# A change to a kernel

A Trainium2 kernel in Tile for eight cores. Each change is traced through the code before it is run; then its result is given, and at the end why.

## The inputs

From the reference program:

~~~python
D_MODEL = 1024
BATCH = 1
SEQ = 1024
DEPTH = 2
CTX_LEN = 256
GRID_W = 64
HGRN_HEADS = 8
HGRN_HEAD_DIM = D_MODEL // HGRN_HEADS
CHUNK = 64
CONV_WIDTH = 3
FFN_HIDDEN = ((8 * D_MODEL + 3 * 256 - 1) // (3 * 256)) * 256
N_HGRN_LAYERS = (DEPTH + 1) // 2
N_CONV_LAYERS = DEPTH // 2
N_MOD = 6
EPS = 1e-6
F_FLOOR = 1e-6
kernel_name = "hybrid_hgrn2_shortconv_dit_trunk"
_drawn_inputs = setup_float32
def setup_float32(seed: int = 0) -> dict:
    key = jax.random.key(0)
    ks = jax.random.split(key, 16)
    d = D_MODEL
    def nrm(k, shape, scale):
        return scale * jax.random.normal(k, shape, jnp.float32)
    return {
        "x": nrm(ks[0], (BATCH, SEQ, d), 1.0),
        "c": nrm(ks[1], (BATCH, d), 1.0),
        "ctx": nrm(ks[2], (BATCH, CTX_LEN, d), 1.0),
        "c_ctx": nrm(ks[3], (d,), 1.0),
        "ada_w": nrm(ks[4], (DEPTH, d, N_MOD * d), 0.5 * d ** -0.5),
        "ada_b": nrm(ks[5], (DEPTH, N_MOD * d), 0.01),
        "norm_w": 1.0 + nrm(ks[6], (DEPTH, 4, d), 0.05),
        "hgrn_w_in": nrm(ks[7], (N_HGRN_LAYERS, d, 5 * d), d ** -0.5),
        "hgrn_w_out": nrm(ks[8], (N_HGRN_LAYERS, d, d), d ** -0.5),
        "hgrn_gnorm": 1.0 + nrm(ks[9], (N_HGRN_LAYERS, HGRN_HEAD_DIM), 0.05),
        "hgrn_lb": 1.0 + nrm(ks[10], (N_HGRN_LAYERS, HGRN_HEADS * HGRN_HEAD_DIM), 0.5),
        "conv_w_in": nrm(ks[11], (N_CONV_LAYERS, d, 3 * d), d ** -0.5),
        "conv_w": nrm(ks[12], (N_CONV_LAYERS, CONV_WIDTH, d), CONV_WIDTH ** -0.5),
        "conv_w_out": nrm(ks[13], (N_CONV_LAYERS, d, d), d ** -0.5),
        "ffn_w_in": nrm(ks[14], (DEPTH, d, 2 * FFN_HIDDEN), d ** -0.5),
        "ffn_w_out": nrm(ks[15], (DEPTH, FFN_HIDDEN, d), FFN_HIDDEN ** -0.5),
    }
def setup_float32(seed=0):
    import zlib
    import numpy as np
    out = dict(_drawn_inputs(seed))
    spreads = {}
    factors = {'ctx': 37.297, 'c_ctx': 26.881, 'hgrn_gnorm': 8.731}
    for name, (base, spread) in spreads.items():
        noise = np.random.default_rng([zlib.crc32(name.encode()), seed]).standard_normal(out[name].shape)
        drawn = base * np.exp(spread * noise) if base else spread * noise
        out[name] = __import__('jax').numpy.asarray(drawn.astype(out[name].dtype))
    for name, factor in factors.items():
        out[name] = (out[name] * factor).astype(out[name].dtype)
    return out
def setup_inputs():
    return {k: jnp.asarray(v).astype(jnp.bfloat16) for k, v in setup_float32(0).items()}
~~~

## The kernel

This version passes the check below. Parts that the changes do not touch are left out, as marked.

~~~python
import numpy as np
import ml_dtypes
import concourse.bass as bass
import concourse.tile as tile
from concourse import mybir
from concourse.libnrt import PhysicalAddress, get_dma_mask_from_physical
A = mybir.AluOpType
AF = mybir.ActivationFunctionType
F32 = mybir.dt.float32
BF = mybir.dt.bfloat16
I32 = mybir.dt.int32
U8 = mybir.dt.uint8
ALL = [list(range(8))]
PSUM = bass.MemoryType.PSUM
EPS = 1e-6
def input_shard_spec():
    return {
        "ffn_w_out": (None, "hbm", None),
        "conv_w_out": (None, "hbm", None),
        "conv_w": (None, None, "hbm"),
    }
# ... lines 22 to 35 stand in the diff
    pc = tc.alloc_tile_pool(name="pc", bufs=1)
    pH = tc.alloc_tile_pool(name="pH", bufs=1, side="right")
    pA = tc.alloc_tile_pool(name="pA", bufs=1, side="right")
    a2a = pc.tile([128, 8, 128], BF, name="a2a")
# ... lines 40 to 55 stand in the diff
                me = arm.pa
                peer = PhysicalAddress(me.node_id, me.rid, me.pnc ^ 1)
                m = get_dma_mask_from_physical(me.phys, peer.phys)
                cc.remote_dma(dst, src, remote_sem=s, pid=peer.pnc, routing_id=peer.rid, dma_engine_mask=m)
            cc.wait_inc(s, 16, acquire=[acq])
        def newton(pool, ss, shape, n, tag):
            m = pool.tile(shape, F32, name=tag + "m", tag=tag + "m")
# ... lines 63 to 70 stand in the diff
                V.scalar_tensor_tensor(y[:], t[:], 1.5, y[:], A.add, A.mult)
# ... lines 72 to 113 stand in the diff
            if q < 2:
                dma(t[:], adaw[0][:, :, bass.ds(pid * 512 + 2048 + 256 * q, 256)])
# ... lines 116 to 121 stand in the diff
        ACT.activation(csig[:], tp[:, 0:16], AF.Sigmoid)
        scT = pA.tile([128, 2, 8], BF, name="scT")
        V.tensor_tensor(scT[:].rearrange("p a b -> p (a b)"), tp[:, 0:16], csig[:], A.mult)
        mp = mmt()
        for blk in range(2):
            for j in range(8):
                PE.matmul(mp[:, blk * 2:blk * 2 + 2], ada0[:, j, blk * 128:(blk + 1) * 128], scT[:, :, j],
                          start=(j == 0), stop=(j == 7))
        m1 = pA.tile([128, 2, 2], F32, name="m1")
        V.tensor_copy(m1[:].rearrange("p a b -> p (a b)"), mp[:, 0:4])
# ... lines 132 to 224 stand in the diff
                w = adc[blk // 2][:, j, (blk % 2) * 128:(blk % 2) * 128 + 128]
                PE.matmul(mp[:, blk:blk + 1], w, scT[:, 0, j:j + 1], start=(j == 0), stop=(j == 7))
        m2 = pH.tile([128, 10], F32, name="m2")
        V.tensor_copy(m2[:], mp[:, 0:10])
        s = cc.sems[next(semi)]
        inc = cc.remote_dma_broadcast_einops(G2[:], m2[:], remote_sem=s, repeat="R p a -> S p R a")
        cc.wait_inc(s, inc, acquire=[G2[:]])
        mL0 = pc.tile([128, 4, 8], F32, name="mL0")
        mL1 = pc.tile([128, 6, 8], F32, name="mL1")
        V.tensor_tensor(mL0[:].rearrange("p a b -> p (a b)").rearrange("p (r k) -> p r k", r=8), G2[:, :, 0:4],
                        ab[:, 16:48].rearrange("p (r k) -> p r k", r=8), A.add)
        V.tensor_tensor(mL1[:].rearrange("p a b -> p (a b)").rearrange("p (r k) -> p r k", r=8), G2[:, :, 4:10],
                        ab[:, 48:96].rearrange("p (r k) -> p r k", r=8), A.add)
# ... lines 238 to 242 left out
        for k, (g, n1, n2, sc, sh) in enumerate(spec):
            gw = pc.tile([128, 8], F32, name=f"gw{k}")
            V.tensor_tensor(gw[:], g, n1, A.mult)
            av = None
            if n2 is not None:
                av = pc.tile([128, 8], F32, name=f"av{k}")
                V.scalar_tensor_tensor(av[:], sc, 1.0, n2, A.add, A.mult)
            seq.append((gw, av, sh))
        xres = pc.tile([128, 8, 128], F32, name="xres")
        tp = tpt()
        for j in range(8):
            PE.transpose(tp[:, j * 128:(j + 1) * 128], xown[:, j * 128:(j + 1) * 128], ident[:])
# ... lines 255 to 358 stand in the diff
        ps.release()
        pH.release()
        pD = tc.alloc_tile_pool(name="pD", bufs=1, side="right", reuse_waits="tile")
        ps = tc.alloc_tile_pool(name="ps2", bufs=1, space=PSUM)
# ... lines 363 to 391 stand in the diff
                V.tensor_tensor(xo[:], xr, yg[:], A.add)
                tp = ps.tile([64, 1024], BF, name="tpf", tag="st", bufs=2)
                for j in range(8):
                    PE.transpose(tp[:, j * 128:(j + 1) * 128], xo[:, j, :], ident[:])
                xf = pD.tile([64, 1024], BF, name=f"xf{h}")
                ACT.activation(xf[:], tp[:], AF.Copy)
                s = cc.sems[next(semi)]
                inc = cc.remote_dma_broadcast_einops(fin[h][:], xf[:], remote_sem=s, repeat="R p f -> S p R f")
                cc.wait_inc(s, inc, acquire=[fin[h][:]])
                dma(outs[0][0].rearrange("(r h p) f -> h p r f", h=2, p=64)[h], fin[h][:])
# ... lines 402 to 420 stand in the diff
            for i in range(11):
                p = ps.tile([128, 2, 128], F32, name="f1", tag="f1", bufs=2)
                for g in range(2):
                    for j in range(8):
                        PE.matmul(p[:, g, :].rearrange("p (a b) -> p a b", a=2), win_t[j // 4][:, j % 4, g, i * 128:(i + 1) * 128],
                                  hc[:, :, j, :], start=(j == 0), stop=(j == 7))
# ... lines 427 to 438 stand in the diff
            V.memset(u[:], 0.0)
            us.append(u)
        def conv(h, stage):
            hc = hcs[stage][h]
            at = pD.tile([128, 4, 128], BF, name="ac", tag="ac", bufs=2)
            for i in range(4):
                p = ps.tile([128, 3, 2, 64], F32, name="f1", tag="f1", bufs=2)
                for g in range(3):
                    for j in range(8):
                        PE.matmul(p[:, g], cwin[:, j, g, i * 128:(i + 1) * 128],
                                  hc[:, :, j, :], start=(j == 0), stop=(j == 7))
                cs = pD.tile([128, 2, 64], F32, name="cs", tag="cs", bufs=2)
                ACT.activation(cs[:], p[:, 1], AF.Copy)
                u = us[i % 2]
                V.tensor_tensor(u[:, :, 1:65], cs[:], p[:, 2], A.mult)
                t = pD.tile([128, 2, 64], F32, name="ctmp", tag="ctmp", bufs=2)
                ACT.activation(t[:], u[:, :, 0:64], AF.Copy, scale=cvw[:, 0, i:i + 1])
# ... lines 456 to 489 stand in the diff
    pdr.release()
    pc.release()
~~~

## The check

Each version is built for the chip and then run in the instruction-level simulator with its race detector on. The run must end, and the outputs must be finite and agree with the reference within bounds. A version can fail by a data race, a semaphore race, a deadlock, NaN or inf, wrong values, a read of memory that it has not written, or a refusal by the build. The simulator fills memory that was never written with NaN and refuses most reads of bytes that still belong to an earlier tile. Tile gives a tile its slot at its first write; tiles of one tag take their slots in the order in which the code first writes them, while other ready work may be reordered; a deadlock over slots is found when the kernel is built. The race detector takes semaphore waits and drains, with what follows from them, as order. Queue order serves between TensorE's matmuls and transposes, except in the row-tile case below; on another engine it does not order a compute instruction's write after an earlier compute instruction's read, whatever the distance. It also counts as data races, when nothing orders them, two engines on one PSUM bank and 32-partition quadrant, reads included; two matmuls from different row tiles of one tiling mode into one bank and quadrant; and two Pool instructions in which different Q7 cores both read or both write the same 16 partitions, the cores being counted from each operand's start partition. A wait on an engine's compute instruction covers its earlier compute instructions. Most reads of SBUF or PSUM bytes last written under another tensor's name are refused, padding included.

## Change 1, to the kernel above

~~~diff
--- before.py
+++ after.py
@@ -22,14 +22,15 @@
 def kernel(tc, ins, outs):
     nc = tc.nc
     ident_np = np.eye(128, dtype=ml_dtypes.bfloat16)
-    mask_np = np.zeros((128, 7, 128), np.uint8)
-    ii = np.arange(128)
-    for l in range(7):
+    ii, tt = np.arange(128)[:, None] % 32, np.arange(256)[None, :] % 32
+    mask_np = np.zeros((128, 5, 256), np.uint8)
+    for l in range(5):
         b = 1 << l
-        mask_np[:, l, :] = ((ii[:, None] // (2 * b) == ii[None, :] // (2 * b))
-                            & (ii[:, None] // b != ii[None, :] // b))
+        mask_np[:, l, :] = (ii // (2 * b) == tt // (2 * b)) & (ii // b != tt // b)
+    dmask_np = (ii == tt).astype(ml_dtypes.bfloat16)
     ident_d = nc.inline_tensor(ident_np, "ident_c")
     mask_d = nc.inline_tensor(mask_np, "mask_c")
+    dmask_d = nc.inline_tensor(dmask_np, "dmask_c")
     pid = nc.sync.partition_id()
     par = pid % 2
     V, ACT, PE, PL = nc.vector, nc.scalar, nc.tensor, nc.gpsimd
@@ -40,16 +41,18 @@
     G1 = pc.tile([128, 8, 2, 2], F32, name="G1")
     G2 = pc.tile([128, 8, 10], F32, name="G2")
     hcs = [[pc.tile([128, 2, 8, 64], BF, name=f"hc{s}{h}") for h in range(2)] for s in range(3)]
-    yrs = [[pc.tile([128, 8, 64], BF, name=f"yr{s}{h}") for h in range(2)] for s in range(3)]
+    yrs = [[[pc.tile([128, 4, 64], BF, name=f"yr{s}{h}{k}") for k in range(2)] for h in range(2)] for s in range(3)]
+    hx = [pA.tile([128, 8, 4, 160], BF, name=f"hx{k}") for k in range(2)]
     pdr = tc.alloc_tile_pool(name="pdr", bufs=1, space=bass.MemoryType.DRAM)
     fin = [pdr.tile([64, 8, 1024], BF, name=f"fin{h}") for h in range(2)]
-    shared = [a2a[:], G1[:], G2[:]] + [t[:, 1] for p in hcs for t in p] + [t[:] for p in yrs for t in p] + [t[:] for t in fin]
+    shared = [a2a[:], G1[:], G2[:], hx[0][:], hx[1][:]] + [t[:, 1] for p in hcs for t in p] + [t[:] for p in yrs for q in p for t in q] + [t[:] for t in fin]
     ident = pc.tile([128, 128], BF, name="ident")
-    mask = pH.tile([128, 7, 128], U8, name="mask")
+    mask = pH.tile([128, 5, 256], U8, name="mask")
+    dmask = pH.tile([128, 256], BF, name="dmask")
     ones = pc.tile([128, 128], BF, name="ones")
     V.memset(ones[:], 1.0)
-    with tc.collective(replica_groups=ALL, shared_outs=shared, sems=20) as cc:
-        semi = iter(range(20))
+    with tc.collective(replica_groups=ALL, shared_outs=shared, sems=30) as cc:
+        semi = iter(range(30))
         def p2p(dst, src, acq):
             s = cc.sems[next(semi)]
             for arm in tc.SwitchCoreId([mybir.EngineType.Pool], n=128):
@@ -63,8 +66,7 @@
             V.tensor_scalar(m[:], ss, 1.0 / n, EPS, A.mult, A.add)
             t = pool.tile(shape, F32, name=tag + "t", tag=tag + "t")
             y = pool.tile(shape, F32, name=tag + "y", tag=tag + "y")
-            V.tensor_scalar(t[:].bitcast(I32), m[:].bitcast(I32), 1, None, A.logical_shift_right)
-            V.tensor_scalar(y[:].bitcast(I32), t[:].bitcast(I32), -1, 0x5f3759df, A.mult, A.add)
+            V.tensor_scalar(y[:].bitcast(I32), m[:].bitcast(I32), -0.5, 0x5f3759df, A.mult, A.add)
             for _ in range(2):
                 V.scalar_tensor_tensor(t[:], y[:], -0.5, y[:], A.mult, A.mult)
                 V.tensor_tensor(t[:], t[:], m[:], A.mult)
@@ -72,42 +74,48 @@
             return y
         ps = tc.alloc_tile_pool(name="ps1", bufs=1, space=PSUM)
         def mmt():
-            return ps.tile([128, 512], F32, name="mm", tag="mm", bufs=4)
+            return ps.tile([128, 512], F32, name="mm", tag="mm", bufs=3)
+        def sct(n=64):
+            return ps.tile([128, 8, n], F32, name="sc", tag="sc", bufs=2)
         def tpt():
-            return ps.tile([128, 1024], BF, name="tp", tag="tp", bufs=2)
-        dma = nc.sync.dma_start
+            return ps.tile([128, 1024], BF, name="tp", tag="tp", bufs=3)
+        DEPTH = 3
+        issued = []
+        def dma(out, in_):
+            i = nc.sync.dma_start(out, in_)
+            i = getattr(i, "ins", i)
+            if len(issued) >= DEPTH:
+                tc.add_manual_dep(i, issued[-DEPTH].name, mybir.DependencyInfo(
+                    mybir.DependencyClass.Sync, mybir.DependencyReason.DATA), reason="pace")
+            issued.append(i)
+        pdma = nc.gpsimd.dma_start
+        sdma = nc.sync.dma_start
         cr = pA.tile([16, 128], BF, name="cr")
-        dma(cr[0:8, :], ins["c"][0].rearrange("(j p) -> j p", p=128))
-        dma(cr[8:16, :], ins["c_ctx"][:].rearrange("(j p) -> j p", p=128))
-        dma(ident[:], ident_d[:, :])
+        sdma(cr[0:8, :], ins["c"][0].rearrange("(j p) -> j p", p=128))
+        sdma(cr[8:16, :], ins["c_ctx"][:].rearrange("(j p) -> j p", p=128))
+        xown = pH.tile([128, 1024], BF, name="xown")
+        sdma(xown[:], ins["x"][0, bass.ds(pid * 128, 128), :])
         ada0 = pA.tile([128, 8, 256], BF, name="ada0")
         adaw = [ins["ada_w"][l].rearrange("(j p) f -> p j f", p=128) for l in range(2)]
-        dma(ada0[:], adaw[0][:, :, bass.ds(pid * 256, 256)])
-        xts = []
-        for i in range(2):
-            t = pA.tile([128, 1024], BF, name=f"ct{i}")
-            dma(t[:], ins["ctx"][0, i * 128:(i + 1) * 128, :])
-            xts.append(t)
-        for i in range(8):
-            t = pA.tile([128, 1024], BF, name=f"xt{i}")
-            dma(t[:], ins["x"][0, i * 128:(i + 1) * 128, :])
-            xts.append(t)
+        sdma(ada0[:], adaw[0][:, :, bass.ds(pid * 256, 256)])
+        cown = pA.tile([32, 1024], BF, name="cown")
+        sdma(cown[:], ins["ctx"][0, bass.ds(pid * 32, 32), :])
+        pdma(ident[:], ident_d[:, :])
         nwr = pA.tile([64, 128], BF, name="nwr")
-        dma(nwr[:], ins["norm_w"].rearrange("l n (j p) -> (l n j) p", p=128))
+        pdma(nwr[:], ins["norm_w"].rearrange("l n (j p) -> (l n j) p", p=128))
         abr = pA.tile([96, 128], BF, name="abr")
-        dma(abr[:], ins["ada_b"].rearrange("l (j p) -> (l j) p", p=128))
+        pdma(abr[:], ins["ada_b"].rearrange("l (j p) -> (l j) p", p=128))
+        W = [pA.tile([128, 8, 128], BF, name=f"W{t}") for t in range(5)]
+        win = ins["hgrn_w_in"][0].rearrange("(j p) f -> p j f", p=128)
+        for t in (2, 0, 3):
+            dma(W[t][:], win[:, :, bass.ds(t * 1024 + pid * 128, 128)])
         cvr = pA.tile([13, 128], BF, name="cvr")
-        dma(cvr[0:12, :], ins["conv_w"][0].rearrange("w (j p) -> (w j) p", p=128))
-        dma(cvr[12:13, :], ins["hgrn_gnorm"][:, :])
-        W = pA.tile([128, 8, 5, 128], BF, name="W")
-        win = ins["hgrn_w_in"][0].rearrange("(j p) f -> p j f", p=128)
-        for t in (2, 3, 0, 1, 4):
-            dma(W[:, :, t, :], win[:, :, bass.ds(t * 1024 + pid * 128, 128)])
-        dma(mask[:], mask_d[:, :, :])
-        xown = pH.tile([128, 1024], BF, name="xown")
-        dma(xown[:], ins["x"][0, bass.ds(pid * 128, 128), :])
-        wout = pc.tile([128, 8, 1024], BF, name="wout", tag="wout")
-        dma(wout[:], ins["hgrn_w_out"][0].rearrange("(j p) f -> p j f", p=128))
+        pdma(cvr[0:12, :], ins["conv_w"][0].rearrange("w (j p) -> (w j) p", p=128))
+        pdma(cvr[12:13, :], ins["hgrn_gnorm"][:, :])
+        pdma(mask[:], mask_d[:, :, :])
+        pdma(dmask[:], dmask_d[:, :])
+        for t in (1, 4):
+            dma(W[t][:], win[:, :, bass.ds(t * 1024 + pid * 128, 128)])
         adc = []
         for q in range(5):
             t = pA.tile([128, 8, 256], BF, name=f"adc{q}", tag="adc", bufs=2)
@@ -116,6 +124,24 @@
             else:
                 dma(t[:], adaw[1][:, :, bass.ds(pid * 768 + 256 * (q - 2), 256)])
             adc.append(t)
+        wout = pc.tile([128, 8, 1024], BF, name="wout", tag="wout")
+        wo_d = ins["hgrn_w_out"][0].rearrange("(j p) f -> p j f", p=128)
+        for q in range(4):
+            dma(wout[:, 2 * q:2 * q + 2, :], wo_d[:, 2 * q:2 * q + 2, :])
+        def fin_load(l, q, pool, tag):
+            t = pool.tile([128, 4, 2, 1408], BF, name=f"fi{l}{q}", tag=tag)
+            w = ins["ffn_w_in"][l].rearrange("(j p) f -> p j f", p=128)
+            for j in range(4):
+                for g in range(2):
+                    dma(t[:, j, g, :], w[:, 4 * q + j, bass.ds(par * 1408 + g * 2816, 1408)])
+            return t
+        def ffn_out_load(l, pool, tag):
+            t = pool.tile([128, 11, 1024], BF, name=f"fo{l}", tag=tag)
+            w = ins["ffn_w_out"][l].rearrange("(j p) f -> p j f", p=128)
+            for k in range(0, 11, 2):
+                dma(t[:, k:min(11, k + 2), :], w[:, k:min(11, k + 2), :])
+            return t
+        f0in = [fin_load(0, q, pc, f"fA{q}") for q in range(2)]
         tp = tpt()
         PE.transpose(tp[:, 0:16], cr[:, :], ident[0:16, 0:16])
         csig = pA.tile([128, 16], F32, name="csig")
@@ -132,93 +158,204 @@
         s = cc.sems[next(semi)]
         inc = cc.remote_dma_broadcast_einops(G1[:], m1[:], remote_sem=s, repeat="R p a b -> S p R a b")
         cc.wait_inc(s, inc, acquire=[G1[:]])
+        ssx = pA.tile([128, 2], F32, name="ssx")
+        V.memset(ssx[:], 1.0)
+        junk = pA.tile([128, 1024], BF, name="junk")
+        junk2 = pA.tile([32, 1024], BF, name="junk2")
+        ACT.activation(junk[:], xown[:], AF.Square, accum_out=ssx[:, 0:1])
+        V.scalar_tensor_tensor(junk2[:], cown[:], 1.0, cown[:], A.mult, A.mult, accum_out=ssx[0:32, 1:2])
+        r = newton(pA, ssx[:], [128, 2], 1024.0, "nx")
+        xn = pA.tile([128, 1024], BF, name="xn")
+        V.tensor_scalar(xn[:], xown[:], r[:, 0:1], None, A.mult)
+        cn = pA.tile([32, 1024], BF, name="cn")
+        V.tensor_scalar(cn[:], cown[:], r[0:32, 1:2], None, A.mult)
         tp = tpt()
         PE.transpose(tp[:, 0:64], nwr[:, :], ident[0:64, 0:64])
         PE.transpose(tp[:, 64:160], abr[:, :], ident[0:96, 0:96])
-        PE.transpose(tp[:, 160:173], cvr[:, :], ident[0:13, 0:13])
-        cst = pc.tile([128, 173], F32, name="cst")
-        V.tensor_copy(cst[:], tp[:, 0:173])
+        cst = pc.tile([128, 160], F32, name="cst")
+        V.tensor_copy(cst[:], tp[:, 0:160])
         nw = cst[:, 0:64].rearrange("p (l n j) -> p l n j", l=2, n=4)
         ab = cst[:, 64:160]
-        cvw = cst[:, 160:172].rearrange("p (w j) -> p w j", w=3)
-        gn = cst[:, 172:173]
         mod1 = pH.tile([128, 2, 16], F32, name="mod1")
         aS = pH.tile([128, 2, 8], F32, name="aS")
         for c in range(2):
             V.tensor_tensor(mod1[:, c, :], G1[:].rearrange("p r a b -> p (r a) b")[:, :, c], ab[:, 0:16], A.add)
             V.scalar_tensor_tensor(aS[:, c, :], mod1[:, c, 8:16], 1.0, nw[:, 0, 0, :], A.add, A.mult)
-        ssx = pA.tile([128, 10], F32, name="ssx")
-        junk = pA.tile([128, 1024], BF, name="junk")
-        junk2 = pA.tile([128, 1024], BF, name="junk2")
-        rsx = []
-        for g0, g1 in ((0, 2), (2, 6), (6, 10)):
-            for i in range(g0, g1):
-                if i % 2 == 0:
-                    ACT.activation(junk[:], xts[i][:], AF.Square, accum_out=ssx[:, i:i + 1])
-                else:
-                    V.scalar_tensor_tensor(junk2[:], xts[i][:], 1.0, xts[i][:], A.mult, A.mult,
-                                           accum_out=ssx[:, i:i + 1])
-            r = newton(pA, ssx[:, g0:g1], [128, g1 - g0], 1024.0, f"nx{g0}")
-            for i in range(g0, g1):
-                V.tensor_scalar(xts[i][:], xts[i][:], r[:, i - g0:i - g0 + 1], None, A.mult)
-        hT = pA.tile([128, 8, 1280], BF, name="hT")
-        def evac(k, dst, src, a, sh):
-            if k % 2 == 0:
-                ACT.activation(dst, src, AF.Identity, bias=sh, scale=a)
-            else:
-                V.tensor_scalar(dst, src, a, sh, A.mult, A.add)
-        for jg in range(2):
-            tp = tpt()
+        ho = [pA.tile([128, 4, 160], BF, name=f"ho{k}") for k in range(2)]
+        tx = tpt()
+        tcx = tpt()
+        for j in range(8):
+            PE.transpose(tx[:, j * 128:(j + 1) * 128], xn[:, j * 128:(j + 1) * 128], ident[:])
+            PE.transpose(tcx[:, j * 32:(j + 1) * 32], cn[:, j * 128:(j + 1) * 128], ident[0:32, 0:32])
+        for k in range(2):
             for j4 in range(4):
-                j = jg * 4 + j4
-                for i in range(2):
-                    PE.transpose(tp[:, j4 * 256 + i * 128:j4 * 256 + i * 128 + 128], xts[i][:, j * 128:(j + 1) * 128], ident[:])
-            for j4 in range(4):
-                j = jg * 4 + j4
-                evac(j, hT[:, j, 0:256], tp[:, j4 * 256:(j4 + 1) * 256], aS[:, 1, j:j + 1], mod1[:, 1, j:j + 1])
-        for j in range(8):
-            tp = tpt()
-            for i in range(8):
-                PE.transpose(tp[:, i * 128:(i + 1) * 128], xts[2 + i][:, j * 128:(j + 1) * 128], ident[:])
-            evac(j, hT[:, j, 256:1280], tp[:], aS[:, 0, j:j + 1], mod1[:, 0, j:j + 1])
+                j = 4 * k + j4
+                V.tensor_scalar(ho[k][:, j4, 32:160], tx[:, j * 128:(j + 1) * 128], aS[:, 0, j:j + 1], mod1[:, 0, j:j + 1],
+                                A.mult, A.add)
+                ACT.activation(ho[k][:, j4, 0:32], tcx[:, j * 32:(j + 1) * 32], AF.Identity, bias=mod1[:, 1, j:j + 1],
+                               scale=aS[:, 1, j:j + 1])
+            s = cc.sems[next(semi)]
+            inc = cc.remote_dma_broadcast_einops(hx[k][:], ho[k][:], remote_sem=s, repeat="R p a b -> S p R a b")
+            cc.wait_inc(s, inc, acquire=[hx[k][:]])
+        hcx = pA.tile([128, 8, 256], BF, name="hcx")
+        for k in range(2):
+            PL.tensor_copy(hcx[:, 4 * k:4 * k + 4, :].rearrange("p j (r t) -> p j r t", r=8),
+                           hx[k][:, :, :, 0:32].rearrange("p r j t -> p j r t"))
         F = [pH.tile([128, 1280], F32, name=f"F{d}") for d in range(2)]
         K = [pH.tile([128, 1280], BF, name=f"K{d}") for d in range(2)]
         Q = [pH.tile([128, 1024], BF, name=f"Q{d}") for d in range(2)]
         q0 = pH.tile([128, 1024], BF, name="q0")
         vt = pH.tile([128, 10, 128], BF, name="vt")
         gs = pH.tile([128, 8, 128], BF, name="gs")
-        def proj(t, lo, hi):
+        def tok(j, n):
+            h = hx[j // 4]
+            return h[:, :, j % 4, 0:32] if n == 0 else h[:, 4 * n - 4:4 * n, j % 4, 32:160]
+        def tchunk(j, i):
+            h = hx[j // 4]
+            return hcx[:, j, i * 128:(i + 1) * 128] if i < 2 else h[:, i - 2, j % 4, 32:160]
+        def proj_mm(p, t, n, j0, j1):
+            for j in range(j0, j1):
+                PE.matmul(p[:, 0:256] if n == 0 else p[:], W[t][:, j, :], tok(j, n), start=(j == 0), stop=(j == 7))
+        cols = [(0, 256), (256, 768), (768, 1280)]
+        def gate_evac(p, d, n):
+            lo, hi = cols[n]
+            ACT.activation(F[d][:, lo:hi], p[:, 0:hi - lo], AF.Sigmoid)
+            ACT.activation(K[d][:, lo:hi], p[:, 0:hi - lo], AF.Sigmoid, scale=-1.0)
+            V.tensor_scalar(F[d][:, lo:hi], F[d][:, lo:hi], 1e-6, None, A.max)
+        pz = [mmt() for _ in range(3)]
+        pq = [sct()[:].rearrange("p a b -> p (a b)") for _ in range(2)]
+        zo = (1, 2, 0)
+        for j0 in (0, 4):
+            for n in zo[:2]:
+                proj_mm(pz[n], 2, n, j0, j0 + 4)
+            for n in range(2):
+                proj_mm(pq[n], 0, n + 1, j0, j0 + 4)
+            proj_mm(pz[0], 2, 0, j0, j0 + 4)
+        for n in zo[:2]:
+            gate_evac(pz[n], 0, n)
+        for n in range(2):
+            ACT.activation(q0[:, 512 * n:512 * n + 512], pq[n], AF.Copy, scale=128.0 ** -0.5)
+        gate_evac(pz[0], 0, 0)
+        for n in zo:
             p = mmt()
-            for j in range(8):
-                PE.matmul(p[:, 0:hi - lo], W[:, j, t, :], hT[:, j, lo:hi], start=(j == 0), stop=(j == 7))
-            return p
+            proj_mm(p, 3, n, 0, 8)
+            gate_evac(p, 1, n)
+        def filler_v():
+            for i0 in (0, 4, 8):
+                n = min(4, 10 - i0)
+                p = mmt()
+                for i in range(n):
+                    for j in range(8):
+                        PE.matmul(p[:, i * 128:(i + 1) * 128], tchunk(j, i0 + i), W[1][:, j, :],
+                                  start=(j == 0), stop=(j == 7))
+                ACT.activation(vt[:, i0:i0 + n, :].rearrange("p a b -> p (a b)"), p[:, 0:n * 128], AF.Copy)
+                yield
+        def filler_g():
+            for i0 in (0, 4):
+                p = mmt()
+                for i in range(4):
+                    for j in range(8):
+                        PE.matmul(p[:, i * 128:(i + 1) * 128], tchunk(j, 2 + i0 + i), W[4][:, j, :],
+                                  start=(j == 0), stop=(j == 7))
+                sg = pA.tile([128, 512], BF, name="sgq", tag="sgq", bufs=2)
+                ACT.activation(sg[:], p[:], AF.Sigmoid)
+                V.tensor_tensor(gs[:, i0:i0 + 4, :].rearrange("p a b -> p (a b)"), p[:], sg[:], A.mult)
+                yield
+        def fillers():
+            yield from filler_v()
+            yield from filler_g()
+        fill = fillers()
+        P = pH.tile([128, 8, 128], BF, name="P")
+        Pc = pH.tile([128, 256], BF, name="Pc")
+        Pd = pH.tile([128, 256], BF, name="Pd")
+        def blocks(lhs, rhs, view=None):
+            t = sct(32)
+            for c in range(8):
+                for q in range(4):
+                    o = c * 128 + q * 32
+                    ov, rv = t[q * 32:(q + 1) * 32, c, :], rhs[:, o:o + 32]
+                    if view is not None:
+                        ov, rv = view(ov), view(rv)
+                    PE.matmul(ov, lhs[:, 256 + o:256 + o + 32], rv, start=True, stop=True)
+            return t[:].rearrange("p a b -> p (a b)")
         for d in range(2):
-            for lo, hi in ((0, 256), (256, 768), (768, 1280)):
-                p = proj(2 + d, lo, hi)
-                ACT.activation(F[d][:, lo:hi], p[:, 0:hi - lo], AF.Sigmoid)
-                ACT.activation(K[d][:, lo:hi], p[:, 0:hi - lo], AF.Sigmoid, scale=-1.0)
-                V.tensor_scalar(F[d][:, lo:hi], F[d][:, lo:hi], 1e-6, None, A.max)
+            V.tensor_tensor(Q[d][:], q0[:], F[d][:, 256:], A.mult)
+            t = blocks(K[d], q0)
             if d == 0:
-                for n in range(2):
-                    p = proj(0, 256 + 512 * n, 768 + 512 * n)
-                    ACT.activation(q0[:, 512 * n:512 * n + 512], p[:], AF.Copy, scale=128.0 ** -0.5)
-        for i0 in (0, 4, 8):
-            n = min(4, 10 - i0)
+                ACT.activation(Pc[:], t, AF.Copy)
+            else:
+                V.tensor_tensor(Pd[:], t, dmask[:], A.mult)
+        T = [F[d][:, 256:] for d in range(2)]
+        RC = [pH.tile([128, 256], F32, name=f"RC{d}") for d in range(2)]
+        one1 = pH.tile([128, 1], F32, name="one1")
+        V.memset(one1[:], 1.0)
+        KT = [pH.tile([128, 10, 128], BF, name=f"KT{d}") for d in range(2)]
+        S0 = [None, None]
+        for l in range(7):
+            b = 1 << l
+            Tn = []
+            for d in range(2):
+                def vw(a, k=1 - d, b=b):
+                    return a.rearrange("p (n two b) -> p n two b", two=2, b=b)[:, :, k, :]
+                if l < 5:
+                    t = blocks(K[d], Q[d], vw)
+                    V.copy_predicated(vw(Pc[:]), vw(mask[:, l, :]), vw(t))
+                elif l == 5:
+                    t = sct(32)
+                    for c in range(8):
+                        for q in (d, d + 2):
+                            o = c * 128 + q * 32
+                            o2 = c * 128 + (q ^ 1) * 32
+                            PE.matmul(t[q * 32:(q + 1) * 32, c, :], K[d][:, 256 + o:256 + o + 32], Q[d][:, o2:o2 + 32],
+                                      start=True, stop=True)
+                    for q in (d, d + 2):
+                        ACT.activation(P[q * 32:(q + 1) * 32, :, (q ^ 1) * 32:(q ^ 1) * 32 + 32],
+                                       t[q * 32:(q + 1) * 32, :, :], AF.Copy)
+                else:
+                    t = sct(64)
+                    for c in range(8):
+                        o, o2 = c * 128 + d * 64, c * 128 + (1 - d) * 64
+                        PE.matmul(t[d * 64:(d + 1) * 64, c, :], K[d][:, 256 + o:256 + o + 64], Q[d][:, o2:o2 + 64],
+                                  start=True, stop=True)
+                    ACT.activation(P[d * 64:(d + 1) * 64, :, (1 - d) * 64:(1 - d) * 64 + 64], t[d * 64:(d + 1) * 64, :, :], AF.Copy)
+                n = 1024 // (2 * b)
+                tv = T[d].rearrange("p (n two) -> p n two", two=2)
+                qv, kv = vw(Q[d][:]), vw(K[d][:, 256:], d)
+                V.tensor_tensor(qv, qv, tv[:, :, d:d + 1].to_broadcast([128, n, b]), A.mult)
+                PL.tensor_tensor(kv, kv, tv[:, :, 1 - d:2 - d].to_broadcast([128, n, b]), A.mult)
+                tn = pH.tile([128, n], F32, name=f"T{l}{d}")
+                V.tensor_tensor(tn[:], tv[:, :, 0], tv[:, :, 1], A.mult)
+                Tn.append(tn[:])
+            T = Tn
+            next(fill, None)
+            if l in (1, 2):
+                d = l - 1
+                if d == 0:
+                    V.tensor_tensor_scan(RC[0][:, ::-1], F[0][:, 255::-1], one1[:].to_broadcast([128, 256]), 1.0, A.mult, A.mult)
+                    V.tensor_tensor(K[0][:, 0:255], K[0][:, 0:255], RC[0][:, 1:256], A.mult)
+                else:
+                    V.tensor_tensor_scan(RC[1][:], F[1][:, 0:256], one1[:].to_broadcast([128, 256]), 1.0, A.mult, A.mult)
+                    V.tensor_tensor(K[1][:, 1:256], K[1][:, 1:256], RC[1][:, 0:255], A.mult)
+        for d in range(2):
+            tp = tpt()
+            for i in range(2):
+                PE.transpose(tp[:, i * 128:(i + 1) * 128], K[d][:, i * 128:(i + 1) * 128], ident[:])
+            ACT.activation(KT[d][:, 0:2, :].rearrange("p a b -> p (a b)"), tp[:, 0:256], AF.Copy)
             p = mmt()
-            for i in range(n):
-                for j in range(8):
-                    PE.matmul(p[:, i * 128:(i + 1) * 128], hT[:, j, (i0 + i) * 128:(i0 + i + 1) * 128], W[:, j, 1, :],
-                              start=(j == 0), stop=(j == 7))
-            ACT.activation(vt[:, i0:i0 + n, :].rearrange("p a b -> p (a b)"), p[:, 0:n * 128], AF.Copy)
-        for i0 in (0, 4):
-            p = mmt()
-            for i in range(4):
-                for j in range(8):
-                    PE.matmul(p[:, i * 128:(i + 1) * 128], hT[:, j, (2 + i0 + i) * 128:(3 + i0 + i) * 128], W[:, j, 4, :],
-                              start=(j == 0), stop=(j == 7))
-            sg = pA.tile([128, 512], F32, name="sgq", tag="sgq", bufs=2)
-            ACT.activation(sg[:], p[:], AF.Sigmoid)
-            V.tensor_tensor(gs[:, i0:i0 + 4, :].rearrange("p a b -> p (a b)"), p[:], sg[:], A.mult)
+            for i in range(2):
+                PE.matmul(p[:, 0:128], KT[d][:, i, :], vt[:, i, :], start=(i == 0), stop=(i == 1))
+            S0[d] = pH.tile([128, 128], F32, name=f"S0{d}")
+            ACT.activation(S0[d][:], p[:, 0:128], AF.Copy)
+        V.tensor_tensor(Pc[:], Pc[:], Pd[:], A.add)
+        Pcv = Pc[:].rearrange("p (a b) -> p a b", a=8)
+        for q in range(4):
+            PL.tensor_copy(P[q * 32:(q + 1) * 32, :, q * 32:(q + 1) * 32], Pcv[q * 32:(q + 1) * 32])
+        tp = tpt()
+        PE.transpose(tp[:, 0:13], cvr[:, :], ident[0:13, 0:13])
+        cst2 = pc.tile([128, 13], F32, name="cst2")
+        V.tensor_copy(cst2[:], tp[:, 0:13])
+        cvw = cst2[:, 0:12].rearrange("p (w j) -> p w j", w=3)
+        gn = cst2[:, 12:13]
         mp = mmt()
         for blk in range(10):
             for j in range(8):
@@ -255,104 +392,52 @@
         ACT.activation(xres[:].rearrange("p a b -> p (a b)"), tp[:], AF.Copy)
         pA.release()
         pB = tc.alloc_tile_pool(name="pB", bufs=1, reuse_waits="tile")
-        def ffn_out_load(l, pool, tag):
-            t = pool.tile([128, 11, 1024], BF, name=f"fo{l}", tag=tag)
-            w = ins["ffn_w_out"][l].rearrange("(j p) f -> p j f", p=128)
-            dma(t[:, 0:6, :], w[:, 0:6, :])
-            dma(t[:, 6:11, :], w[:, 6:11, :])
-            return t
-        def fin_load(l, q, pool, tag):
-            t = pool.tile([128, 4, 2, 1408], BF, name=f"fi{l}{q}", tag=tag)
-            w = ins["ffn_w_in"][l].rearrange("(j p) f -> p j f", p=128)
-            for g in range(2):
-                dma(t[:, :, g, :], w[:, 4 * q:4 * q + 4, bass.ds(par * 1408 + g * 2816, 1408)])
-            return t
-        f0in = [fin_load(0, q, pB, f"fA{q}") for q in range(2)]
         f0out = ffn_out_load(0, pB, "f0out")
-        P = pH.tile([128, 8, 128], BF, name="P")
-        ksum = pH.tile([128, 1024], BF, name="ksum")
-        PL.tensor_tensor(ksum[:], K[0][:, 256:], K[1][:, 256:], A.add)
+        Sb = [[None] * 8, [None] * 8]
+        orders = (list(range(8)), list(range(7, -1, -1)))
+        dSs = []
         for d in range(2):
-            V.tensor_tensor(Q[d][:], q0[:], F[d][:, 256:], A.mult)
-        for h in range(2):
-            p = mmt()
-            for c in range(4):
-                cc_ = (4 * h + c) * 128
-                PE.matmul(p[:, c * 128:(c + 1) * 128], ksum[:, cc_:cc_ + 128], q0[:, cc_:cc_ + 128], start=True, stop=True)
-            ACT.activation(P[:, 4 * h:4 * h + 4, :].rearrange("p a b -> p (a b)"), p[:], AF.Copy)
-        T = F
-        for l in range(7):
-            b = 1 << l
-            sp = [mmt() for _ in range(2)]
+            tp = tpt()
+            for i in range(8):
+                PE.transpose(tp[:, i * 128:(i + 1) * 128], K[d][:, 256 + i * 128:256 + (i + 1) * 128], ident[:])
+            ACT.activation(KT[d][:, 2:10, :].rearrange("p a b -> p (a b)"), tp[:], AF.Copy)
+        S = [S0[0], S0[1]]
+        for k in range(8):
             for d in range(2):
-                for c in range(8):
-                    ov = sp[c // 4][:, (c % 4) * 128:(c % 4) * 128 + 128].rearrange("p (n two b) -> p n two b", two=2, b=b)[:, :, 1 - d, :]
-                    qv = Q[d][:, c * 128:(c + 1) * 128].rearrange("p (n two b) -> p n two b", two=2, b=b)[:, :, 1 - d, :]
-                    PE.matmul(ov, K[d][:, (c + 2) * 128:(c + 3) * 128], qv, start=True, stop=True)
-            for h in range(2):
-                V.copy_predicated(P[:, 4 * h:4 * h + 4, :], mask[:, l:l + 1, :].to_broadcast([128, 4, 128]),
-                                  sp[h][:].rearrange("p (a b) -> p a b", a=4))
-            Tn = []
-            for d in range(2):
-                n = 1280 // (2 * b)
-                tv = T[d][:].rearrange("p (n two) -> p n two", two=2)
-                qv = Q[d][:].rearrange("p (n two b) -> p n two b", two=2, b=b)[:, :, 1 - d, :]
-                kv = K[d][:].rearrange("p (n two b) -> p n two b", two=2, b=b)[:, :, d, :]
-                nq = 1024 // (2 * b)
-                V.tensor_tensor(qv, qv, tv[:, n - nq:, d:d + 1].to_broadcast([128, nq, b]), A.mult)
-                PL.tensor_tensor(kv, kv, tv[:, :, 1 - d:2 - d].to_broadcast([128, n, b]), A.mult)
-                tn = pH.tile([128, n], F32, name=f"T{l}{d}", tag=f"T{l}{d}")
-                V.tensor_tensor(tn[:], tv[:, :, 0], tv[:, :, 1], A.mult)
-                Tn.append(tn)
-            T = Tn
-        Sb = [[None] * 10, [None] * 10]
-        KT = [pH.tile([128, 10, 128], BF, name=f"KT{d}") for d in range(2)]
-        for d, order in ((0, list(range(10))), (1, [1, 0] + list(range(9, 1, -1)))):
-            for g0, g1 in ((0, 2), (2, 10)):
-                tp = tpt()
-                for i in range(g0, g1):
-                    PE.transpose(tp[:, (i - g0) * 128:(i - g0 + 1) * 128], K[d][:, i * 128:(i + 1) * 128], ident[:])
-                ACT.activation(KT[d][:, g0:g1, :].rearrange("p a b -> p (a b)"), tp[:, 0:(g1 - g0) * 128], AF.Copy)
-        for d, order in ((0, list(range(10))), (1, [1, 0] + list(range(9, 1, -1)))):
-            S = None
-            for k in range(9):
-                c = order[k]
-                if k % 4 == 0:
-                    dp = mmt()
-                dS = dp[:, (k % 4) * 128:(k % 4) * 128 + 128]
-                PE.matmul(dS, KT[d][:, c, :], vt[:, c, :], start=True, stop=True)
-                Sn = pH.tile([128, 128], F32, name=f"S{d}", tag=f"S{d}", bufs=2)
-                if S is None:
-                    V.tensor_copy(Sn[:], dS)
-                else:
-                    V.scalar_tensor_tensor(Sn[:], S[:], T[d][:, c:c + 1], dS, A.mult, A.add)
-                S = Sn
-                nx = order[k + 1]
-                if nx >= 2:
-                    sb = pH.tile([128, 128], BF, name=f"Sb{d}{nx}")
-                    PL.tensor_copy(sb[:], S[:])
-                    Sb[d][nx] = sb
-        op = [ps.tile([128, 512], F32, name="o", tag="o", bufs=2) for _ in range(2)]
+                c = orders[d][k]
+                sb = pH.tile([128, 128], BF, name=f"Sb{d}{c}")
+                PL.tensor_copy(sb[:], S[d][:])
+                Sb[d][c] = sb
+                if k < 7:
+                    if k % 4 == 0:
+                        dSs = (dSs + [None, None])[-2:] if d == 0 else dSs
+                        dSs[d] = mmt()
+                    dS = dSs[d][:, (k % 4) * 128:(k % 4) * 128 + 128]
+                    PE.matmul(dS, KT[d][:, c + 2, :], vt[:, c + 2, :], start=True, stop=True)
+                    Sn = pH.tile([128, 128], F32, name=f"S{d}", tag=f"S{d}", bufs=2)
+                    V.scalar_tensor_tensor(Sn[:], S[d][:], T[d][:, c:c + 1], dS, A.mult, A.add)
+                    S[d] = Sn
         sso = pH.tile([128, 8], F32, name="sso")
         junk3 = pH.tile([128, 128], BF, name="junk3")
         og = pH.tile([128, 8, 128], BF, name="og")
-        for c in range(8):
-            o = op[c // 4][:, (c % 4) * 128:(c % 4) * 128 + 128]
-            PE.matmul(o, P[:, c, :], vt[:, c + 2, :], start=True, stop=False)
-            PE.matmul(o, Q[0][:, c * 128:(c + 1) * 128], Sb[0][c + 2][:], start=False, stop=False)
-            PE.matmul(o, Q[1][:, c * 128:(c + 1) * 128], Sb[1][c + 2][:], start=False, stop=True)
-        for c in range(8):
-            o = op[c // 4][:, (c % 4) * 128:(c % 4) * 128 + 128]
-            ACT.activation(junk3[:], o, AF.Square, accum_out=sso[:, c:c + 1])
-        ro = newton(pH, sso[:], [128, 8], 128.0, "no")
-        for c in range(8):
-            o = op[c // 4][:, (c % 4) * 128:(c % 4) * 128 + 128]
-            V.scalar_tensor_tensor(og[:, c, :], o, ro[:, c:c + 1], gs[:, c, :], A.mult, A.mult)
-        tp = tpt()
-        for c in range(8):
-            PE.transpose(tp[:, c * 128:(c + 1) * 128], og[:, c, :], ident[:])
+        tpo = None
         ogT = pH.tile([128, 8, 128], BF, name="ogT")
-        ACT.activation(ogT[:].rearrange("p a b -> p (a b)"), tp[:], AF.Copy, scale=gn)
+        tpo = tpt()
+        for gi, grp in enumerate(((3, 4, 2, 5), (1, 6, 0, 7))):
+            op = ps.tile([128, 512], F32, name="o", tag="tp", bufs=3)
+            for k, c in enumerate(grp):
+                o = op[:, k * 128:(k + 1) * 128]
+                PE.matmul(o, P[:, c, :], vt[:, c + 2, :], start=True, stop=False)
+                PE.matmul(o, Q[0][:, c * 128:(c + 1) * 128], Sb[0][c][:], start=False, stop=False)
+                PE.matmul(o, Q[1][:, c * 128:(c + 1) * 128], Sb[1][c][:], start=False, stop=True)
+                ACT.activation(junk3[:], o, AF.Square, accum_out=sso[:, 4 * gi + k:4 * gi + k + 1])
+            ro = newton(pH, sso[:, 4 * gi:4 * gi + 4], [128, 4], 128.0, f"no{gi}")
+            for k, c in enumerate(grp):
+                o = op[:, k * 128:(k + 1) * 128]
+                V.scalar_tensor_tensor(og[:, c, :], o, ro[:, k:k + 1], gs[:, c, :], A.mult, A.mult)
+            for k, c in enumerate(grp):
+                PE.transpose(tpo[:, c * 128:(c + 1) * 128], og[:, c, :], ident[:])
+        ACT.activation(ogT[:].rearrange("p a b -> p (a b)"), tpo[:], AF.Copy, scale=gn)
         s = cc.sems[next(semi)]
         inc = cc.remote_dma_broadcast_einops(a2a[:], ogT[:], remote_sem=s, rearrange="R p S f -> S p R f")
         cc.wait_inc(s, inc, acquire=[a2a[:]])
@@ -363,29 +448,36 @@
         cwin = pD.tile([128, 8, 3, 512], BF, name="cwin")
         cw = ins["conv_w_in"][0].rearrange("(j p) f -> p j f", p=128)
         for g in range(3):
-            dma(cwin[:, :, g, :], cw[:, :, bass.ds(g * 1024 + par * 512, 512)])
+            for q in range(2):
+                dma(cwin[:, 4 * q:4 * q + 4, g, :], cw[:, 4 * q:4 * q + 4, bass.ds(g * 1024 + par * 512, 512)])
+        cwo = pc.tile([128, 4, 1024], BF, name="cwo", tag="wout")
+        cwo_d = ins["conv_w_out"][0].rearrange("(j p) f -> p j f", p=128)
+        for q in range(2):
+            dma(cwo[:, 2 * q:2 * q + 2, :], cwo_d[:, 2 * q:2 * q + 2, :])
         f1in = [fin_load(1, 0, pD, "f1in0")]
-        cwo = pc.tile([128, 4, 1024], BF, name="cwo", tag="wout")
-        dma(cwo[:], ins["conv_w_out"][0].rearrange("(j p) f -> p j f", p=128))
         def ypt():
-            return ps.tile([128, 8, 2, 64], F32, name="y", tag="y", bufs=2)
+            return [ps.tile([128, 4, 2, 64], F32, name="y", tag="y", bufs=4) for _ in range(2)]
         def act_t(name, dt=F32):
             return pD.tile([128, 8, 64], dt, name=name, tag=name, bufs=2)
         def bc(v):
             return v.unsqueeze(2).to_broadcast([128, 8, 64])
-        def rms(src, tag):
+        def rms(srcs, tag):
             sq = act_t("sq", BF)
-            ACT.activation(sq[:], src, AF.Square)
             st = ps.tile([128, 64], F32, name="st", tag="st", bufs=2)
-            for j in range(8):
-                PE.matmul(st[:], ones[:], sq[:, j, :], start=(j == 0), stop=(j == 7))
+            n = 8 // len(srcs)
+            for k, src in enumerate(srcs):
+                ACT.activation(sq[:, k * n:(k + 1) * n], src, AF.Square)
+                for j in range(k * n, k * n + n):
+                    PE.matmul(st[:], ones[:], sq[:, j, :], start=(j == 0), stop=(j == 7))
             return newton(pD, st[:], [128, 64], 1024.0, tag)
-        def chain(h, stage, ysum):
+        def chain(h, stage, ys):
             gw, av, sh = seq[stage]
             xr = xres[:, :, h * 64:(h + 1) * 64]
             yg = act_t("yg")
-            V.tensor_tensor(yg[:], ysum, bc(gw[:]), A.mult)
-            r = rms(ysum, f"na{h}")
+            E = V if stage == 0 else PL
+            for k in range(2):
+                E.tensor_tensor(yg[:, 4 * k:4 * k + 4], ys[k], gw[:, 4 * k:4 * k + 4].unsqueeze(2).to_broadcast([128, 4, 64]), A.mult)
+            r = rms(ys, f"na{h}")
             V.tensor_tensor(yg[:], yg[:], r[:].unsqueeze(1).to_broadcast([128, 8, 64]), A.mult)
             if stage == 3:
                 xo = act_t("xo", BF)
@@ -402,19 +494,28 @@
                 return
             V.tensor_tensor(xr, xr, yg[:], A.add)
             t = act_t("xa")
-            r = rms(xr, f"nb{h}")
-            V.tensor_tensor(t[:], xr, bc(av[:]), A.mult)
+            PL.tensor_tensor(t[:], xr, bc(av[:]), A.mult)
+            r = rms([xr], f"nb{h}")
             V.tensor_tensor(t[:], t[:], r[:].unsqueeze(1).to_broadcast([128, 8, 64]), A.mult)
             hc = hcs[stage][h]
             V.tensor_tensor(hc[:, 0], t[:], bc(sh), A.add)
             p2p(hc[:, 1], hc[:, 0], hc[:, 1])
-        def partial(h, stage, yp):
-            ys = act_t("ys", BF)
-            ACT.activation(ys[:], yp[:, :, 1, :], AF.Copy)
-            p2p(yrs[stage][h][:], ys[:], yrs[stage][h][:])
+        def outproj(h, stage, wo_t, at, n):
+            yp = ypt()
             ysum = act_t("ysum")
-            V.tensor_tensor(ysum[:], yp[:, :, 0, :], yrs[stage][h][:], A.add)
-            return ysum
+            for k in range(2):
+                for j in range(4):
+                    for i in range(n):
+                        jo = 4 * k + j
+                        PE.matmul(yp[k][:, j].rearrange("p a b -> p (a b)"), wo_t[:, i, jo * 128:(jo + 1) * 128], at[:, i, :],
+                                  start=(i == 0), stop=(i == n - 1))
+                ys = pD.tile([128, 4, 64], BF, name="ys", tag="ys", bufs=4)
+                ACT.activation(ys[:], yp[k][:, :, 1, :], AF.Copy)
+                yr = yrs[stage][h][k]
+                p2p(yr[:], ys[:], yr[:])
+            for k in range(2):
+                V.tensor_tensor(ysum[:, 4 * k:4 * k + 4], yp[k][:, :, 0, :], yrs[stage][h][k][:], A.add)
+            return [ysum[:, 0:4], ysum[:, 4:8]]
         def ffn(h, stage, win_t, wo_t):
             hc = hcs[stage][h]
             at = pD.tile([128, 11, 128], BF, name="at", tag="at", bufs=2)
@@ -427,12 +528,7 @@
                 sg = pD.tile([128, 128], F32, name="sg", tag="sg", bufs=2)
                 ACT.activation(sg[:], p[:, 0, :], AF.Silu)
                 V.tensor_tensor(at[:, i, :], sg[:], p[:, 1, :], A.mult)
-            yp = ypt()
-            for jo in range(8):
-                for i in range(11):
-                    PE.matmul(yp[:, jo].rearrange("p a b -> p (a b)"), wo_t[:, i, jo * 128:(jo + 1) * 128], at[:, i, :],
-                              start=(i == 0), stop=(i == 10))
-            return yp
+            return outproj(h, stage, wo_t, at, 11)
         us = []
         for k in range(2):
             u = pD.tile([128, 2, 66], F32, name=f"u{k}")
@@ -456,34 +552,26 @@
                 V.scalar_tensor_tensor(t[:], u[:, :, 1:65], cvw[:, 1, i:i + 1], t[:], A.mult, A.add)
                 V.scalar_tensor_tensor(t[:], u[:, :, 2:66], cvw[:, 2, i:i + 1], t[:], A.mult, A.add)
                 V.tensor_tensor(at[:, i, :].rearrange("p (a b) -> p a b", a=2), t[:], p[:, 0], A.mult)
-            yp = ypt()
-            for jo in range(8):
-                for i in range(4):
-                    PE.matmul(yp[:, jo].rearrange("p a b -> p (a b)"), cwo[:, i, jo * 128:(jo + 1) * 128], at[:, i, :],
-                              start=(i == 0), stop=(i == 3))
-            return yp
+            return outproj(h, stage, cwo, at, 4)
         yp = ypt()
-        yv = yp[:].rearrange("p j a b -> p j (a b)")
         for jo in range(8):
             for h in range(8):
-                PE.matmul(yv[:, jo], wout[:, h, jo * 128:(jo + 1) * 128], a2a[:, h, :], start=(h == 0), stop=(h == 7))
+                PE.matmul(yp[jo // 4][:, jo % 4].rearrange("p a b -> p (a b)"), wout[:, h, jo * 128:(jo + 1) * 128], a2a[:, h, :],
+                          start=(h == 0), stop=(h == 7))
         for h in range(2):
-            ysum = act_t("ysum")
-            ACT.activation(ysum[:], yp[:, :, h, :], AF.Copy)
-            chain(h, 0, ysum[:])
+            chain(h, 0, [yp[0][:, :, h, :], yp[1][:, :, h, :]])
         for stage in range(1, 4):
             for h in range(2):
                 if stage == 1:
-                    yp = ffn(h, 0, f0in, f0out)
+                    ys = ffn(h, 0, f0in, f0out)
                 elif stage == 2:
-                    yp = conv(h, 1)
+                    ys = conv(h, 1)
                 else:
                     if h == 0:
-                        f1in.append(fin_load(1, 1, pB, "fA0"))
-                        f1out = ffn_out_load(1, pB, "fA1")
-                    yp = ffn(h, 2, f1in, f1out)
-                ysum = partial(h, stage - 1, yp)
-                chain(h, stage, ysum[:])
+                        f1in.append(fin_load(1, 1, pc, "fA0"))
+                        f1out = ffn_out_load(1, pc, "fA1")
+                    ys = ffn(h, 2, f1in, f1out)
+                chain(h, stage, ys)
         ps.release()
         pD.release()
         pB.release()
~~~

### Trace

1. The hunks in order.
- Constants: mask becomes `[128, 5, 256]`; dmask is new.
- Shared tiles: 12 `yrs`, 2 `hx` in pA, `sems=30`.
- `newton`: one integer seed instruction.
- PSUM tags: mm 3, sc 2, tp 3.
- Loads: paced by `add_manual_dep`; `f0in` moves to pc.
- Norm: own rows only, with `hx` broadcast.
- Projections: read `hx` and `hcx`; fillers are generators.
- Levels: diagonal 32-wide blocks into `Pc`, off-diagonal blocks into `P`; context by scan.
- States, output groups, `outproj` halves, `chain` partly on Pool.

2. PSUM. In ps1, mm, sc and tp tiles are each at most 2 KiB: 3 + 2 + 3 = 8 banks. `op` is `[128, 512]` F32 under tag tp, also one bank. In ps2, y 4, st 2, f1 2 give 8. `tpo` takes its slot at its first write, after the first `op` group; three live tiles meet three slots. Closed.

3. Does SBUF fit while pc, pH and pA coexist?
- pc: fA 45056, wout 16384, hcs 12288, yrs 6144, xres 4096, a2a 2048, the rest 2208: 88224.
- pH: F 10240, level T 8128, K 5120, KT 5120, Q 4096, Sb 4096, vt 2560, nine 2048-byte items (q0, gs, P, RC, S, og, ogT, xown, and S0 with Pc and Pd) 18432, mask 1280, dmask 512, the rest 768: 60352.
- pA: hx 20480, W 10240, adc 8192, ada0 4096, hcx 4096, ho 2560, six 2048-byte items (cown, junk, junk2, xn, cn, sgq) 12288, the rest 1280: 63232.

The total is 211808 against about 212,800 (about 208 KiB). It fits by about 1,000 bytes. The later phase, with pB and pD, is smaller.

4. Semaphores: G1 1, hx 2, G2 1, a2a 1, `p2p` in `chain` 6, in `outproj` 3·2·2 = 12, fin 2. That is 25 of 30, each used once. Each receive buffer is likewise written once.

5. Can pacing deadlock? Each paced load waits for the third one before it. `adc[2]` also waits for `adc[0]`, whose readers are the `mp` matmuls. Those need `scT`, from unpaced loads, and none of the W loads stands behind `adc`. wout and `f0in` do stand behind it, but `mp` does not need them. Closed.

6. `newton`: m bits times -0.5 plus 0x5f3759df in fp32 gives the usual seed with coarse low bits, and two iterations follow. Rows 32 to 127 of `ssx[:, 1]` hold 1.0 from the memset. Finite.

7. Projections. `tok(j, 0)` is `[128, 8, 32]` into `p[:, 0:256]`; `tok(j, 1)` is `[128, 4, 128]` into a 512-wide output. The counts agree, though the ranks differ. Elsewhere the code matches ranks, as in `.rearrange("p (a b) -> p a b", a=2)`. Whether the builder requires that is not printed; it stays a small risk. Interleaved `pz` and `pq` groups lie in separate banks.

8. Block matmuls contract over all 128 partitions and write 32 partitions, so only column tiles differ. The Trainium skill's tensor engine and PSUM pages let different column tiles use one bank on disjoint partitions. Nothing accumulates, so `start=True` clearing a quadrant does no harm.

9. Are unwritten PSUM columns read? At l = 0 each `ov` covers 16 alternate columns, and `vw(t)` reads the same alternation over 256. At l = 4 the halves are 16 wide inside each 32. At l = 5, d = 0 rows of q = 0, 2 are written and read; at l = 6, 64 rows by 8·64 columns. No gap.

10. Is `P` complete? Level 5 fills blocks (0,1), (1,0), (2,3), (3,2); level 6 fills both off-diagonal 64 halves; the diagonal 32-blocks come from `Pc`. Its diagonal is K0·q0 plus `Pd`, which is K1·q0 masked, taken before K changes. Values agree.

11. Context. `RC[0][t]` is the product of F from t to 255, and K[0..254] takes RC[1..255]. Direction 1 mirrors it: K[1..255] takes RC[0..254], matching the old order `[1, 0]`. After seven levels T has 8 columns, one per chunk. State k = 0 copies S0; k = 6 is the last update, so `Sb` has all eight. At k = 4 `dSs` is renewed for both directions. Fillers yield 3 + 2 = 5 times, all done by l = 4.

12. Pool instructions at a start partition other than 0: `PL.tensor_copy(P[q * 32:(q + 1) * 32, :, q * 32:(q + 1) * 32], Pcv[q * 32:(q + 1) * 32])`. Counted from the operand's start, q = 1 has core 0 read and write partitions 32 to 47, and core 1 has 48 to 63. The neighbours on Pool are 128-partition instructions: `PL.tensor_tensor(kv, kv, ...)` before and `PL.tensor_copy(sb[:], S[d][:])` after. There core 2 reads and writes partitions 32 to 47.

13. Does a wait separate them? The q = 1 copy needs `V.tensor_tensor(Pc[:], Pc[:], Pd[:], A.add)`. That add needs the l = 4 `copy_predicated` and `Pd`. Neither needs the l = 6 `kv` product, and the l = 6 Vector work reads the T tiles and Q, not that K result. The level-6 `kv` results are first read by the main K transposes, which the add does not follow. So the copy's wait does not cover the last `kv` instructions.

14. On the other side, the first `sb` copies read S0, made on ScalarE from context K, and write fresh `sb` tiles. They touch neither `P` nor `Pc`, so no data dependency makes them wait for the four copies. The Trainium skill's GPSIMD page says consecutive Pool instructions are no barrier between Q7 cores: a core starts the next instruction when its own share is done.

15. Is a byte overlap needed? `Pc` and `P` differ from K, S0 and `sb`, so no bytes clash. The check's rule, however, speaks of different cores both reading or both writing the same 16 partitions, and a shared read of bytes alone would harm nothing. Read as stated, core 0 and core 2 on partitions 32 to 47 are a counted race. The four copies among themselves use disjoint partitions.

16. The rest. `chain` with `E = PL` reads `ysum` in SBUF; stage 0 uses V on PSUM. Other Pool operations, `hcx` included, start at partition 0 with 128 partitions. `ys` has four slots. `fo1` is 22528 bytes, as large as the fA1 slot.

17. Arithmetic, space, slots and semaphores hold on the printed lines. The first expected fault is the quadrant-by-quadrant Pool copy beside full-width Pool work with no wait between them: a data race. Rank mismatch in `proj_mm` ranks below it. Doubt remains over hidden waits that the builder may add.

Verdict before the run: it fails with a data race (chance of passing: 37 in 100).

### Result

The version passed the check.

## Why change 1 passed

A near version was refused by the build:

~~~text
AssertionError: matmul: the stationary operand (lhsT) lowers to [[5120, 128], [640, 4], [1, 32]], which must be a [K, M] pattern with exactly one free dimension (got 3 dims including the partition dim); slice or rearrange lhsT so its free dims merge (the compiler back end: "RHS AP can only have one free dimension")
~~~

From that version to this one:

~~~diff
--- before.py
+++ after.py
@@ -198,4 +198,8 @@
             inc = cc.remote_dma_broadcast_einops(hx[k][:], ho[k][:], remote_sem=s, repeat="R p a b -> S p R a b")
             cc.wait_inc(s, inc, acquire=[hx[k][:]])
+        hcx = pA.tile([128, 8, 256], BF, name="hcx")
+        for k in range(2):
+            PL.tensor_copy(hcx[:, 4 * k:4 * k + 4, :].rearrange("p j (r t) -> p j r t", r=8),
+                           hx[k][:, :, :, 0:32].rearrange("p r j t -> p j r t"))
         F = [pH.tile([128, 1280], F32, name=f"F{d}") for d in range(2)]
         K = [pH.tile([128, 1280], BF, name=f"K{d}") for d in range(2)]
@@ -209,5 +213,5 @@
         def tchunk(j, i):
             h = hx[j // 4]
-            return h[:, 4 * i:4 * i + 4, j % 4, 0:32] if i < 2 else h[:, i - 2, j % 4, 32:160]
+            return hcx[:, j, i * 128:(i + 1) * 128] if i < 2 else h[:, i - 2, j % 4, 32:160]
         def proj_mm(p, t, n, j0, j1):
             for j in range(j0, j1):
~~~

The place most easily broken was the V projection of the context rows. After the change tokens arrive rank by rank in `hx`, so 128 context tokens are four ranks of 32 columns. As a stationary operand that is the refused pattern `[[5120, 128], [640, 4], [1, 32]]`: 640 is one rank's 4·160 elements. The message's rule is that lhsT has exactly one free dimension.

Here `tchunk` returns `hcx[:, j, i * 128:(i + 1) * 128] if i < 2`, one run of 128 columns. The `PL.tensor_copy` pair fills it in rank order, and its read of `hx[k][:]` waits through `acquire=[hx[k][:]]`. For i >= 2, `h[:, i - 2, j % 4, 32:160]` was already one run. `tok` keeps its two free dimensions legally, because it is the moving operand.

The Pool copies of `P` at start partitions 32, 64 and 96 are the other risk. The run reported no race there. What orders them against the `kv` products and the `sb` copies is not shown: level 4's Vector work, which `Pc` needs, follows `kv` only up to level 3, and the printed code shows neither the inserted waits nor the scheduled order. That pass settles nothing about the chip.

The trace in hindsight. Steps 15 and 17 went wrong, resting on step 13's unproved conclusion. They took `PL.tensor_copy(P[q * 32:(q + 1) * 32, ...` beside full-width Pool work as a race for want of a data dependency, although step 17 admitted unseen waits. Step 12's count of the cores and step 14's finding that no data dependency joins the `sb` copies to the copies of `P` are true. No order in which the scheduler places these Pool instructions was established; their place in the text was assumed to be their place in the queue, although other ready work may be reordered. The printed code shows that the copies share no tile with `kv` or `sb`, but does not by itself show which waits fall between.

Step 7 looked at `tok`, the moving operand, and raised only a rank mismatch. No step visited `tchunk(j, i0 + i)` as the stationary operand in `filler_v`, nor the `hcx` copies beyond step 16's remark on partitions. Step 13's "does not cover" is an inference, not a result. Step 3's margin of about 1,000 bytes is consistent with the build.

To carry over. When a change alters the layout of gathered data, check each matmul's stationary slice separately from its moving slice: outside DoubleRow the stationary one must merge to a single free dimension, while the moving one here may keep two.
